# A change to a kernel

A Trainium2 kernel in raw Bass. Each change is traced through the code before it is run; then its result is given, and at the end why.

## The inputs

From the reference program:

~~~python
D_MODEL = 2048
BATCH = 1
SEQ = 256
DEPTH = 1
GDN_HEAD_DIM = 128
GDN_HEADS = D_MODEL // GDN_HEAD_DIM
GDN_WIDTH = GDN_HEADS * GDN_HEAD_DIM
CONV_K = 4
CHUNK = 64
SWA_HEAD_DIM = 64
SWA_Q_HEADS = D_MODEL // SWA_HEAD_DIM
SWA_KV_HEADS = SWA_Q_HEADS // 8
SWA_Q_WIDTH = SWA_Q_HEADS * SWA_HEAD_DIM
SWA_KV_WIDTH = SWA_KV_HEADS * SWA_HEAD_DIM
WINDOW = 128
N_BRANCH = 2
D_FF = 4 * D_MODEL
PROJ_SIZES = (3 * GDN_WIDTH, GDN_WIDTH, GDN_HEADS, GDN_HEADS, SWA_Q_WIDTH, SWA_KV_WIDTH, SWA_KV_WIDTH, N_BRANCH * D_MODEL)
D_IN = 3 * GDN_WIDTH + GDN_WIDTH + 2 * GDN_HEADS + SWA_Q_WIDTH + 2 * SWA_KV_WIDTH + N_BRANCH * D_MODEL
NORM_EPS = 1e-6
kernel_name = "hybrid_gdn_swa_gated_parallel_trunk"
_drawn_inputs = setup_inputs
def setup_inputs(seed: int = 0) -> dict:
    key = jax.random.key(seed)
    ks = jax.random.split(key, 16)
    f32 = jnp.float32
    nrm = lambda k, shape, scale: jax.random.normal(k, shape, f32) * scale
    dt = jnp.exp(jax.random.uniform(ks[5], (DEPTH, GDN_HEADS), f32, np.log(1e-3), np.log(1e-1)))
    return {
        "x": jax.random.normal(ks[0], (BATCH, SEQ, D_MODEL), f32),
        "norm1_g": 1.0 + nrm(ks[1], (DEPTH, D_MODEL), 0.02),
        "w_in": nrm(ks[2], (DEPTH, D_MODEL, D_IN), D_MODEL ** -0.5),
        "conv_w": nrm(ks[3], (DEPTH, CONV_K, 3 * GDN_WIDTH), CONV_K ** -0.5),
        "a_log": jnp.log(jax.random.uniform(ks[4], (DEPTH, GDN_HEADS), f32, 1.0, 16.0)),
        "dt_bias": dt + jnp.log(-jnp.expm1(-dt)),
        "gdn_norm_g": 1.0 + nrm(ks[6], (DEPTH, GDN_HEAD_DIM), 0.02),
        "attn_sinks": nrm(ks[7], (DEPTH, SWA_Q_HEADS), 0.5),
        "w_branch_gdn": nrm(ks[8], (DEPTH, GDN_WIDTH, D_MODEL), GDN_WIDTH ** -0.5),
        "w_branch_swa": nrm(ks[9], (DEPTH, SWA_Q_WIDTH, D_MODEL), SWA_Q_WIDTH ** -0.5),
        "w_out": nrm(ks[10], (DEPTH, D_MODEL, D_MODEL), D_MODEL ** -0.5),
        "norm2_g": 1.0 + nrm(ks[11], (DEPTH, D_MODEL), 0.02),
        "w_ff_up": nrm(ks[12], (DEPTH, D_MODEL, D_FF), D_MODEL ** -0.5),
        "w_ff_down": nrm(ks[13], (DEPTH, D_FF, D_MODEL), D_FF ** -0.5),
        "final_norm_g": 1.0 + nrm(ks[14], (D_MODEL,), 0.02),
    }
def setup_inputs(seed=0):
    import zlib
    import numpy as np
    out = dict(_drawn_inputs(seed))
    spreads = {}
    factors = {'norm1_g': 4.347,
     'gdn_norm_g': 8.0,
     'attn_sinks': 142.203,
     'norm2_g': 12.745,
     'final_norm_g': 21.416}
    for name, (base, spread) in spreads.items():
        noise = np.random.default_rng([zlib.crc32(name.encode()), seed]).standard_normal(out[name].shape)
        drawn = base * np.exp(spread * noise) if base else spread * noise
        out[name] = jnp.asarray(drawn.astype(out[name].dtype))
    for name, factor in factors.items():
        out[name] = (out[name] * factor).astype(out[name].dtype)
    return out
~~~

## The kernel

This version passes the check below. Parts that the changes do not touch are left out, as marked.

~~~python
from contextlib import ExitStack
import concourse.bass as bass
from concourse import mybir
import numpy as np
ALU = mybir.AluOpType
ACT = mybir.ActivationFunctionType
F32 = mybir.dt.float32
F32R = mybir.dt.float32r
U32 = mybir.dt.uint32
AX_X = mybir.AxisListType.X
P = 128
T = 256
NT = T // P
D = 2048
KT = D // P
DFF = 4 * D
NB = 512
HG = 4
NG = 4
C = 64
NCH = T // C
U = NT * HG
HQ = 8
CK = 2
CPO = KT // CK
# ... lines 26 to 67 left out
PAIRS, QUADS = HQ // 2, HQ // 4
SWA_MIXED, SWA_TURN = (2, 18), (13, 29)
Q = 32
UP_T, UP_HI, UP_LO = range(0, 8), 10, 13
PAIR_T, PAIR_HI, PAIR_LO = range(0, 8), (10, 12), (12, 14)
# ... lines 73 to 79 stand in the diff
            return where.enter_context(nc.sbuf_tensor(name, shape, dt))
        def sem(name):
            return ctx.enter_context(nc.semaphore(name))
        masks = sb("masks_sb", [P, 4 * P + 16 * C])
        colp = sb("colp_sb", [P, 48 * 4 + 2 * KT + 3])
# ... lines 85 to 93 left out
        xres = sb("xres", [P, NT, D])
        kT = sb("kT", [P, 4, T])
        vs = sb("vs", [P, NT, 4 * C])
        with ExitStack() as first:
            wba = sb("wba", [P, 2 * NB], F32R, first)
        with ExitStack() as mixers:
            og_hi = sb("og_hi", [P, KT, T], F32R, mixers)
            og_lo = sb("og_lo", [P, KT, T], F32R, mixers)
            with ExitStack() as gdn:
                rawg = sb("rawg", [P, 4, NT, NB], where=gdn)
                cT = sb("cT", [P, HG, T], where=gdn)
                vb = sb("vb", [P, NT, NB], where=gdn)
                kn = sb("kn", [P, NT, NB], where=gdn)
                qn = sb("qn", [P, NT, NB], where=gdn)
                kq = sb("kq", [P, HG, NCH * P], where=gdn)
                zs = sb("zs", [P, HG, T], where=gdn)
                mats = sb("mats", [P, 7, U, C], where=gdn)
                solve = sb("solve", [P, U, 2, C], where=gdn)
                S = sb("S", [P, HG, P], where=gdn)
                scall = sb("scall", [P, 9 * 32], where=gdn)
                scg = sb("scg", [P, 9 * U], where=gdn)
                cwg = sb("cwg", [P, 3, HG, 4], where=gdn)
                rg = sb("rg", [P, 5, 8], where=gdn)
            with ExitStack() as swa:
                os_hi = sb("os_hi", [P, KT, T], F32R, swa)
                os_lo = sb("os_lo", [P, KT, T], F32R, swa)
                gb = sb("gb", [P, NT, NB], where=swa)
                qTs = sb("qTs", [P, 4, T], where=swa)
                dist = sb("dist_sb", [P, 4 * P], where=swa)
                sbuf_s = sb("sbuf_s", [P, 4, 3 * P], where=swa)
                prob = sb("prob", [P, 4, 2 * P], where=swa)
                probT = sb("probT", [P, 4, 2 * P], where=swa)
                prob32 = sb("prob32", [P, 8 * P], where=swa)
                keyed = sb("keyed", [P, 8 * P], where=swa)
                rmax = sb("rmax", [P, HQ, 2], where=swa)
                negm = sb("negm", [P, HQ, 2], where=swa)
                lsum = sb("lsum", [P, HQ, 2], where=swa)
                esink = sb("esink", [P, HQ, 2], where=swa)
        with ExitStack() as mlp:
            act_hi = sb("act_hi", [P, 32, T], F32R, mlp)
            act_lo = sb("act_lo", [P, 32, T], F32R, mlp)
            rbuf = sb("rbuf", [P, 2, NT, NB], where=mlp)
            nat = sb("nat", [P, NT, D], where=mlp)
            fgain = sb("fgain_sb", [P, D], where=mlp)
        acc = ctx.enter_context(nc.psum_tensor("acc", [P, 2, NT, NB], F32))
        J = ctx.enter_context(nc.psum_tensor("J", [P, 4, NB], F32))
        ident, tri, chunk_ones, ones = (masks[:, i * P:(i + 1) * P] for i in range(4))
# ... lines 141 to 146 stand in the diff
        k_bounce, q_bounce, v_bounce, o_bounce = (
            nc.dram_tensor(f"{i}_bounce", (P, U * P), F32, kind="Internal").ap() for i in "kqvo")
        p_bounce = nc.dram_tensor("p_bounce", (P, 8 * P), F32, kind="Internal").ap()
        keyed_q = keyed[:].rearrange("k (r w t i) -> k w t r i", r=P // Q, w=4, t=NT)
        last_cut = prob32[:].rearrange("k (w n) -> k w n", w=4)
        k_rows, q_rows = (xres[:, t, 0:U * P] for t in range(NT))
# ... lines 153 to 160 left out
        def row_scale(k, t):
            return stat[:, 16 + 2 * k + t:17 + 2 * k + t]
        Q_SCALE, GATE_SCALE = 3, 4
# ... lines 164 to 177 left out
        def head(a, c, hd):
            return a[:, (c * HG + hd) * C:(c * HG + hd + 1) * C]
        def by_chunk(a, hd):
            return a.rearrange("p (c n) -> p c n", c=NCH)[:, :, hd * C:(hd + 1) * C]
        def halves():
            return [(slice(ck * C, ck * C + C), slice((1 - ck) * C, (2 - ck) * C)) for ck in range(2)]
# ... lines 184 to 192 left out
        def by_quarter(a):
            return a.rearrange("p (q m i) -> p m q i", q=P // Q, m=HG)
        def by_head(a):
            return a.rearrange("p (m q i) -> p m q i", q=P // Q, m=HG)
# ... lines 197 to 200 left out
        def unit(rows, u):
            return rows.rearrange("p (q u i) -> p u q i", q=P // Q, u=U)[:, u]
        def of_unit(a):
            return a.rearrange("p (q i) -> p q i", q=P // Q)
        def o_rows(g):
            return xres[:, 1, U * P:] if g < NG - 1 else rawg[:, ITEM_V].rearrange("p t n -> p (t n)")
# ... lines 207 to 209 left out
            m, par = divmod(hd, 2)
            return J[:, 1, (2 + m) * P:(3 + m) * P] if par else J[:, 2, m * P:(m + 1) * P]
        def og_head(og, g, hd):
            return og[:, g * HG + hd].rearrange("p (c a j) -> p c a j", c=NCH, j=Q)
        def o_turned(g, m, par):
# ... lines 215 to 220 stand in the diff
        def scu(kind):
            return scg[:, kind * U:(kind + 1) * U]
        def wide(a, n):
            return a.unsqueeze(2).broadcast_to([a.shape[0], a.shape[1], n])
# ... lines 225 to 235 left out
        X_COLS = (slice(0, NB // 2), slice(NB // 2, NB), *(slice(i * NB, (i + 1) * NB) for i in range(1, 4)))
        ident_in, colp_in = sem("ident_in"), sem("colp_in")
        first_in = [sem(f"first_in{c}") for c in range(2)]
        first_hi, first_lo, first_turn = (sem(n) for n in ("first_hi", "first_lo", "first_turn"))
        params_in, x_in, x_back, raw_in = sem("params_in"), [sem(f"x_in{i}") for i in range(5)], [sem(f"x_back{i}") for i in range(4)], [sem(f"raw_in{i}") for i in range(RING)]
        hi_ready, lo_ready, chunk_used = sem("hi_ready"), sem("lo_ready"), sem("chunk_used")
        ssq_x, sum_link, sum_ready, half_ready, r_x = (
            sem(n) for n in ("ssq_x", "sum_link", "sum_ready", "half_ready", "r_x"))
        turn_T, turn_hi, turn_lo = sem("turn_T"), sem("turn_hi"), sem("turn_lo")
        wba_ready, ba_done, baT_ready, ba_T, ba_link, ba_act = (
            sem(n) for n in ("wba_ready", "ba_done", "baT_ready", "ba_T", "ba_link", "ba_act"))
        g_ready, decay_done, sc_ready = sem("g_ready"), sem("decay_done"), sem("sc_ready")
        rawg_done, cw_ready, par_ready = sem("rawg_done"), sem("cw_ready"), sem("par_ready")
        front_out, front_in, front_T = sem("front_out"), sem("front_in"), sem("front_T")
        k_T32, k_out, k_in, q_T32, q_out, q_in = (sem(n) for n in ("k_T32", "k_out", "k_in", "q_T32", "q_out", "q_in"))
        v_T32, v_out, v_in, o_T32, o_out, o_in = (sem(n) for n in ("v_T32", "v_out", "v_in", "o_T32", "o_out", "o_in"))
        conv_0, conv_tap, tanh_done, silu_done = (
            sem(n) for n in ("conv_0", "conv_tap", "tanh_done", "silu_done"))
        vb_done, nsq_done, nssq_done, nr_link, nr_done, norm_done = (
            sem(n) for n in ("vb_done", "nsq_done", "nssq_done", "nr_link", "nr_done", "norm_done"))
        inv_link, beta_done, beta_rows = sem("inv_link"), sem("beta_done"), sem("beta_rows")
        nq_done = sem("nq_done")
        rows_rhs, rows_done, arg_done, exp_done, mask_done = (
            sem(n) for n in ("rows_rhs", "rows_done", "arg_done", "exp_done", "mask_done"))
        kk_done, kqp_done, kqm_done, at_ready, x0_link, xu_link, u0_ready, bt_ready, vpass, w_ready, zpass, inv_done, solve_set = (
            sem(n) for n in ("kk_done", "kqp_done", "kqm_done", "at_ready", "x0_link", "xu_link", "u0_ready", "bt_ready", "vpass", "w_ready", "zpass", "inv_done", "solve_set"))
        qt_done, qt_copied = sem("qt_done"), sem("qt_copied")
        s_ready, p1_done, rh_done, p2_done, vo_done, vq_done, o_done, p3_done = (
            sem(n) for n in ("s_ready", "p1_done", "rh_done", "p2_done", "vo_done", "vq_done", "o_done", "p3_done"))
        osq_done, ossq_done, or_done, on_done, og_hi_done, og_lo_done = (
            sem(n) for n in ("osq_done", "ossq_done", "or_done", "on_done", "og_hi_done", "og_lo_done"))
        kv_a, kv_d, kv_T, kT_done, sq_a, sq_d = (sem(n) for n in ("kv_a", "kv_d", "kv_T", "kT_done", "sq_a", "sq_d"))
# ... lines 268 to 273 stand in the diff
        gate_done, merged, merge_link = sem("gate_done"), sem("merged"), sem("merge_link")
        relu_done, relu_sq, up_T, act_hi_done, act_lo_done = (
            sem(n) for n in ("relu_done", "relu_sq", "up_T", "act_hi_done", "act_lo_done"))
        x_added, y_dve, y_act, y_out = sem("x_added"), sem("y_dve"), sem("y_act"), sem("y_out")
        half_used, half_added, nat_ready, nat_link = (sem(n) for n in ("half_used", "half_added", "nat_ready", "nat_link"))
        block = ctx.enter_context(nc.Block())
        @block.sync
        def _(sp):
            def x_part(n):
                cols = X_COLS[n]
                sp.dma_start(xres[:, :, cols], x[:, :, cols]).then_inc(x_in[n], 16)
# ... lines 285 to 292 left out
            def front_write(k):
# ... lines 294 to 297 left out
                sp.dma_start(bounce[k % 2], slot(n)).then_inc(front_out, 16)
            def front_read(k):
# ... lines 300 to 304 left out
                kept = bounce[k % 2].rearrange("(q j) (t p f) -> j p t q f", j=Q, t=NT, p=P // Q)
                for p in range(P // Q):
                    for t in range(NT):
                        sp.dma_start(fronts[k % 3 % 2][p * Q:(p + 1) * Q].rearrange("j (t q f) -> j t q f", t=NT, q=P // Q)[:, t],
                                     kept[:, p, t]).then_inc(front_in, 16)
            def quarters(dst, kept, done):
                for to in range(P // Q):
                    sp.dma_start(dst[to * Q:(to + 1) * Q].rearrange("i (r f) -> i r f", r=P // Q),
                                 kept.rearrange("(r i) (p f) -> i p r f", i=Q, p=P // Q)[:, to]).then_inc(done, 16)
# ... lines 314 to 356 left out
                    for i in range(RING):
                        sp.wait_ge(lo_ready, RING * q + (i - RING + 1))
                        sp.dma_start(raw[:, i], weights[bass.ds(RING * q + i, 1)].rearrange(
                            "a p n -> p (a n)")).then_inc(raw_in[i], 16)
            first_swa = OUT_MIX1 * CPO // RING
# ... lines 362 to 367 stand in the diff
                        sp.wait_ge(p_T32, n + 1)
                        sp.dma_start(p_bounce, prob32[:]).then_inc(p_out, 16)
                    if c == CPO * n + SP_PROB[1]:
                        sp.wait_ge(p_out, 16 * (n + 1))
                        if n:
                            sp.wait_ge(pv_done, n)
# ... lines 374 to 379 stand in the diff
            stream(last_mixed // RING, OUT_FF * CPO // RING)
            sp.dma_start(fgain[:], fgain_d).then_inc(dist_in, 16)
            stream(OUT_FF * CPO // RING, N_CHUNKS // RING)
            for t in range(NT):
                for n, w in enumerate(Y_DVE):
# ... lines 385 to 388 left out
        def _(pe):
            mm, tr = nc.tensor.matmul, nc.tensor.transpose
            def product(par, t, aT_hi, aT_lo, c, k, first, last):
                kt = c * CK + k
                w, tok, o = slice(k * NB, (k + 1) * NB), slice(t * P, (t + 1) * P), acc[:, par, t]
# ... lines 394 to 404 left out
            def opening():
                def part(k, aT, w, start=False):
                    for t in range(NT):
                        ins = mm(acc[:, 0, t], aT[:, k, t * P:(t + 1) * P], w[:, k // CK, k % CK * NB:(k % CK + 1) * NB],
# ... lines 409 to 416 left out
                bank(0, 0, xres)
                for c in range(2):
# ... lines 419 to 427 left out
                    bank(0, c + 1, xres)
                    pe.wait_ge(hi_ready, c + 1)
                    part(k + 1, hT_hi, w_hi)
                    if c == 1:
                        bank(0, 3, xres)
# ... lines 433 to 465 left out
            def rows(half):
                return slice(half * C, half * C + C)
            def spread(even, odd, lhs, rhs, done):
                for a in range(U // 2):
                    for b, bank in enumerate((even, odd)):
                        for ck in range(2):
                            r, to = rows(ck), rows(ck ^ b)
                            ins = mm(J[to, bank, a * C:(a + 1) * C], lhs[r, 2 * a + b], rhs[r, 2 * a + b],
# ... lines 474 to 553 left out
            def turn_q(j):
                pe.wait_ge(sq_a, j + 1)
                pe.wait_ge(sq_d, j + 1)
                for m in range(HG):
                    for t in range(NT):
                        ins = tr(J[:, m, (2 + t) * P:(3 + t) * P],
                                 xres[:, t, j * NB + m * P:j * NB + (m + 1) * P], ident)
                ins.then_inc(q_T, 1)
            def values(n):
                j = n // QUADS
                if n < LAST_QUAD:
                    pe.wait_ge(p_in, 16 * (P // Q) * (n + 1))
                    pe.wait_ge(prev_cut, n + 1)
                pe.wait_ge(os_lo_done, min(n, LAST_QUAD - 1))
                at = 3 * P if n < LAST_QUAD else 2 * P
                for a in range(2):
                    for t in range(NT):
                        for s in range(t + 1):
                            for pb in range(2):
                                w = 2 * a + pb
                                o = J[pb * C:(pb + 1) * C, 2 * a + t, at:at + P]
                                if n == LAST_QUAD:
                                    turned = last_cut[:, w, s * P:(s + 1) * P] if t else prob[:, w, 0:P]
                                elif t:
                                    turned = probT[:, w, s * P:(s + 1) * P]
                                else:
                                    o, turned = o.rearrange("d (r i) -> d r i", i=Q), keyed_q[:, w, 0]
                                ins = mm(o, vs[:, s, j * C:(j + 1) * C], turned, start=(s == 0), stop=(s == t))
                ins.then_inc(pv_done, 1)
            def scores(n):
                j, q = divmod(n, QUADS)
                for a in range(2):
                    for pb in range(2):
                        r = slice(pb * C, pb * C + C)
                        mm(J[:, 2 * a + pb, 0:P], qTs[r, 2 * q + a, 0:P], kT[r, j, 0:P], start=True, stop=True)
                        ins = mm(J[:, 2 * a + pb, P:3 * P], qTs[r, 2 * q + a, P:T], kT[r, j], start=True, stop=True)
                ins.then_inc(score_done, 1)
# ... lines 591 to 594 left out
                            ins = tr(J[:, 2 * t + a, pb * P:(pb + 1) * P], prob[:, 2 * a + pb, t * P:(t + 1) * P], ident)
                ins.then_inc(p_T, 1)
            def swa_step(h, j):
                if j == 0 and h == 0:
                    turn_q(0)
# ... lines 600 to 607 stand in the diff
                            pe.wait_ge(bias_done, 2 * n)
                        scores(n)
                    if h == SWA_TURN[q]:
                        if n == LAST_QUAD:
# ... lines 612 to 621 stand in the diff
                    pe.wait_ge(wba_ready, 2)
                    for kt in range(KT):
                        w = slice(kt * 64, (kt + 1) * 64)
                        o = J[0:64, 1, 0:T]
                        mm(o, wba[:, w], hT_hi[:, kt, :], start=(kt == 0), stop=False)
# ... lines 627 to 642 left out
            def turning_x(c):
                for i in ((), (), (4,), (5,), (6,), (7,), (), ())[c]:
                    pe.wait_ge(x_in[i // 2 + 1], 16)
                    bank(0, i, xres)
                pe.wait_ge(turn_lo, c + 1)
            def turn_last(k, filled, value):
                def job(h):
                    if h == 4:
                        pe.wait_ge(filled, value)
                        for b in range(2):
                            bank(k, 6 + b, xres)
# ... lines 654 to 678 left out
            free5 = [[(rawg_done, 15)], [(rawg_done, 16)], [(kv_a, 1), (kv_d, 1)],
                     [(sq_a, 1), (sq_d, 1)], [(sq_a, 2), (sq_d, 2)]]
# ... lines 681 to 686 left out
            pe.wait_ge(sq_a, 3)
            pe.wait_ge(sq_d, 3)
            def mix1(j):
                c0 = j * (2 * CPO) + OUT_MIX1 * CPO
                output(c0, 1, hT_hi, hT_lo, [(gate_done, j)], lambda h: swa_step(h, j), h0=0)
                output(c0 + CPO, 0, og_hi, og_lo, [(sq_a, 4), (sq_d, 4), (merged, j)], lambda h: swa_step(h, j), h0=16)
# ... lines 693 to 700 left out
            for j in range(4):
# ... lines 702 to 704 left out
                output(c0 + CPO, 0, os_hi, os_lo, [(merged, j + 4), (os_lo_done, 4 * QUADS)])
# ... lines 706 to 732 left out
        def _(act):
            A = nc.scalar.activation
            def split(q, k):
# ... lines 736 to 741 left out
                A(w_hi[:, slot], raw[:, slot], ACT.Copy).then_inc(hi_ready, 1)
# ... lines 743 to 786 left out
            def norm_squares(g):
                act.wait_ge(k_in, 16 * (P // Q) * (g + 1))
# ... lines 789 to 793 left out
            def q_squares(g):
                act.wait_ge(q_in, 16 * (P // Q) * (g + 1))
# ... lines 796 to 798 left out
            def gdn_step(h, g):
# ... lines 800 to 831 left out
                if h == ACT_VB:
                    act.wait_ge(v_in, 16 * (P // Q) * (g + 1))
                    act.wait_ge(nr_done, g + 1)
                    act.wait_ge(silu_done, 4 * g + 3)
                    for u in range(U):
                        ins = A(of_unit(vb3[:, u]), unit(v_rows, u), ACT.Copy, scale=scu(BHALF)[:, u:u + 1])
# ... lines 838 to 843 left out
                if h == ACT_SOLVE:
                    act.wait_ge(inv_done, LEVELS * g + (LEVELS - 1))
                    A(solve[:, 0::2, 0], uq[:, 0::2], ACT.Copy)
                    for r, at in halves():
                        ins = A(solve[r, 1::2, 0], uq[at, 1::2], ACT.Copy)
# ... lines 849 to 854 left out
                if h == ACT_QT:
                    act.wait_ge(qt_done, g + 1)
                    qt = [J[:, bank, 0:U * C // 2].rearrange("p (a c) -> p a c", c=C) for bank in (3, 2)]
                    A(solve[:, 0::2, 1], qt[0], ACT.Copy)
                    for r, at in halves():
                        ins = A(solve[r, 1::2, 1], qt[1][at], ACT.Copy)
                    ins.then_inc(qt_copied, 1)
                for c in range(NCH):
                    if h == ACT_VO[c]:
                        act.wait_ge(p2_done, NCH * g + (c + 1))
                        A(VO[:, 0:2 * P], J[:, 1, 0:2 * P], ACT.Copy).then_inc(vo_done, 1)
                        if c == 0:
                            A(vU[:, 0:2 * P], J[:, 3, 0:2 * P], ACT.Copy).then_inc(o_done, 1)
                        else:
                            A(VO[:, 2 * P:4 * P], J[:, 3, 0:2 * P], ACT.Copy).then_inc(vq_done, 1)
# ... lines 870 to 876 left out
            def og_step(h, g):
                if g >= 0 and h == OG_AT[g]:
                    act.wait_ge(o_in, 16 * (P // Q) * (g + 1))
                    for b in range(2):
                        for par in range(2):
                            ins = A(og_head(og_hi, g, 2 * b + par), o_turned(g, b, par), ACT.Copy, scale=gdn_gain)
                        ins.then_inc(og_hi_done, 1)
            def take_q(j):
                act.wait_ge(q_T, j + 1)
                A(qTs[:, 0:2].rearrange("p a (t q) -> p a t q", t=NT), spare(0).rearrange("p a (t q) -> p a t q", t=NT),
                  ACT.Copy).then_inc(qT_a, 1)
            def take_values(n):
                act.wait_ge(pv_done, n + 1)
                act.wait_ge(bias_done, min(2 * n + 6, 4 * PAIRS))
# ... lines 891 to 893 left out
                for a in range(2):
                    ins = A(os_hi[:, 2 * n + a].rearrange("p (t q) -> p t q", t=NT), J[:, 2 * a:2 * a + 2, at:at + P], ACT.Copy)
                ins.then_inc(os_hi_done, 1)
            def swa_step(h, j):
                if j == 0 and h == 0:
                    take_q(0)
# ... lines 900 to 912 left out
                for q in range(QUADS):
                    n = QUADS * j + q
                    if h == OS_HI[q] and n > 1:
                        take_values(n - 2)
                    if h == SWA_TURN[q]:
                        if n == LAST_QUAD:
# ... lines 919 to 926 stand in the diff
            A(part[:, 0, 0:1], stat[:, 4:5], ACT.Copy)
            def first_split(c, k, landed, done):
                w = slice(k * NB, (k + 1) * NB)
                act.wait_ge(landed, 16)
                A(w_hi[:, c, w], raw[:, c, w], ACT.Copy).then_inc(done, 1)
# ... lines 932 to 942 left out
            def decay_step(h):
                if h < 2 * 2 * 4 and h % 2 == 0:
# ... lines 945 to 949 left out
                    A(nat1[:, t, w], xres[:, t, w], ACT.Square, accum_out=part[:, t, i:i + 1]).then_inc(ssq_x, 1)
                if h == 17:
                    act.wait_ge(params_in, 64)
                    A(wba_hi, w_ba_sb, ACT.Copy).then_inc(wba_ready, 1)
# ... lines 954 to 963 left out
                if h == 32:
# ... lines 965 to 967 left out
                    A(fl(DCOL), J[:, 1, 0:32], ACT.Copy)
# ... lines 969 to 977 left out
            def window(q0, jobs):
                for n in range(4):
                    def ops(n=n):
# ... lines 981 to 984 left out
                        if n == ITEM_Z:
                            for ck in range(2):
                                for par in range(2):
                                    r, to = halves()[ck][0], halves()[par][1]
                                    for t in range(NT):
                                        ins = A(z_units[to, 4 * t + 2 * ck:4 * t + 2 * ck + 2],
                                                acc[r, n % 2, t].rearrange("p (m a e) -> p a m e", m=2, a=2)[:, par],
                                                ACT.Copy, scale=row_scale(0, t)[r])
                        else:
                            for t in range(NT):
                                ins = A(by_quarter(rawg[:, n, t]), by_head(acc[:, n % 2, t]), ACT.Copy,
                                        scale=row_scale(0, t))
# ... lines 997 to 1011 left out
            def kv_step(h):
# ... lines 1013 to 1015 left out
                if h == 66:
                    act.wait_ge(kv_T, 1)
                    for b in range(2):
                        ins = A(kT[:, 2 * b:2 * b + 2], J[:, b].rearrange("p (a t) -> p a t", a=2), ACT.Copy)
                    ins.then_inc(kT_done, 1)
            for n in range(5):
                def ops(n=n):
                    if n == 0:
                        act.wait_ge(k_out, 16 * NG)
                        A(kdup[:, 0].rearrange("p (k d c) -> p k d c", k=4, d=2),
                          acc[:, 0, 0, 0:T].rearrange("p (k c) -> p k c", k=4).unsqueeze(2).broadcast_to([P, 4, 2, C]), ACT.Copy,
# ... lines 1027 to 1033 stand in the diff
            def gate(par, k):
                def ops():
                    if not isinstance(k, int) or k > 0:
                        act.wait_ge(merged, k)
                    for t in range(NT):
                        ins = A(gb[:, t], acc[:, par, t], ACT.Tanh, scale=row_scale(GATE_SCALE, t))
# ... lines 1040 to 1064 left out
            def relu(p, par, k, skip):
                def ops():
# ... lines 1067 to 1070 left out
                    for t in range(NT):
                        ins = A(rbuf[:, p, t], acc[:, par, t], ACT.Relu, scale=row_scale(1, t))
                    ins.then_inc(relu_done, 1)
                return ops
            def up_job(p, kt, cnt):
                def job(h):
                    if h == UP_HI:
                        act.wait_ge(up_T, cnt)
                        A(act_hi[:, bass.ds(kt, 4), :], turned_up(p).rearrange("p (a t) -> p a t", a=4), ACT.Copy).then_inc(act_hi_done, 1)
# ... lines 1080 to 1097 left out
            for t in range(NT):
                for i, w in enumerate(LAST):
                    act.wait_ge(half_added, 2 * t + i + 1)
                    A(rbuf[:, 0, t, i * NB // 2:(i + 1) * NB // 2], xres[:, t, w], ACT.Square, scale=D ** -0.5,
# ... lines 1102 to 1104 left out
                for i, w in enumerate(Y_ACT):
                    if i:
                        act.wait_ge(nat_link, 2 * t + 1)
                    A(nat[:, t, w], nat[:, t, w], ACT.Copy, scale=row_scale(2, t)).then_inc(y_act, 1)
# ... lines 1109 to 1111 left out
        def _(dve):
            V = nc.vector
            tt, ts, stt = V.tensor_tensor, V.tensor_scalar, V.scalar_tensor_tensor
# ... lines 1115 to 1167 left out
            def take_front(n, g):
                k = 3 * g + n
                dve.wait_ge(front_in, 16 * 8 * (k + 1))
                V.transpose(front(n).rearrange("p m (b j) -> p b m j", j=Q),
                            fronts[n % 2].rearrange("p (b m i) -> p b m i", m=HG, i=Q)).then_inc(front_T, 1)
            def back_turn(a, n, done):
                V.transpose(slot(n).rearrange("p (r u i) -> p r u i", r=P // Q, u=U),
                            a.rearrange("p (u r j) -> p r u j", r=P // Q, u=U)).then_inc(done, 1)
            def gdn_step(h, g):
                if h == DVE_CW:
                    V.tensor_copy(cwg[:], conv_w[:, :, bass.ds(g * HG, HG), :]).then_inc(cw_ready, 1)
# ... lines 1179 to 1214 left out
                if h == DVE_ROWS:
                    dve.wait_ge(rows_done, g + 1)
                    tt(mat(M_V), J[:, 2].rearrange("p (u c) -> p u c", u=U), wide(scu(DCOL), C), ALU.subtract).then_inc(x0_link, 1)
                    dve.wait_ge(x0_link, g + 1)
                    ts(mat(M_X), mat(M_V), 0.0, None, ALU.min)
                    ts(mat(M_U), mat(M_V), 0.0, None, ALU.max).then_inc(arg_done, 1)
                if h == DVE_NK:
                    dve.wait_ge(nsq_done, 2 * g + 1)
                    ts(rg[:, 0], rg[:, 0], 1.0, 4 * EPS, ALU.mult, ALU.add).then_inc(nssq_done, 1)
                    dve.wait_ge(nssq_done, g + 1)
                    V.reciprocal(rg[:, 4], rg[:, 0]).then_inc(inv_link, 1)
# ... lines 1226 to 1264 left out
                for c in range(NCH):
# ... lines 1266 to 1281 left out
                    if h == DVE_S[c]:
                        dve.wait_ge(p3_done, 3 * g + (c + 1))
                        if c == 0:
                            V.tensor_copy(S[:, 0::2], J[:, 2, 0:2 * P].rearrange("p (m e) -> p m e", m=2))
                            V.tensor_copy(S[:, 1::2], J[:, 1, 2 * P:4 * P].rearrange("p (m e) -> p m e", m=2)).then_inc(s_ready, 1)
# ... lines 1287 to 1302 left out
                if h == DVE_OT:
                    dve.wait_ge(on_done, g + 1)
                    V.transpose(o_turning.rearrange("p (q u j) -> p q u j", q=P // Q, u=U),
                                vU.rearrange("p (u q i) -> p q u i", q=P // Q, u=U)).then_inc(o_T32, 1)
# ... lines 1307 to 1316 left out
            def take_q(j):
                dve.wait_ge(q_T, j + 1)
                V.tensor_copy(qTs[:, 2:4].rearrange("p a (t q) -> p a t q", t=NT),
                              spare(1).rearrange("p a (t q) -> p a t q", t=NT)).then_inc(qT_d, 1)
            def take_values(n):
# ... lines 1322 to 1326 left out
                ins.then_inc(os_lo_done, 1)
            def cut_step(n):
                if 0 <= n < LAST_QUAD:
                    dve.wait_ge(p_in, 16 * (P // Q) * (n + 1))
# ... lines 1331 to 1333 left out
                    prev, cut = (probT[:, :, i * P:(i + 1) * P].rearrange("p w (r i) -> p w r i", i=Q) for i in range(2))
                    own = dist[:, 3 * P:4 * P].rearrange("p (r i) -> p r i", i=Q).unsqueeze(1).broadcast_to([P, 4, P // Q, Q])
# ... lines 1336 to 1338 left out
            def swa_step(h, j):
                if j == 0 and h == 0:
                    take_q(0)
                for i in range(PAIRS):
                    pair, a = slice(2 * i, 2 * i + 2), i % 2
                    two = slice(2 * a, 2 * a + 2)
                    if h == BIAS[i]:
                        dve.wait_ge(score_done, QUADS * j + i // 2 + 1)
# ... lines 1347 to 1354 left out
                        ins.then_inc(bias_done, 1)
                        dve.wait_ge(bias_done, PAIRS * j + (i + 1))
                        tt(sbuf_s[:, two, P:2 * P], sbuf_s[:, two, P:2 * P], sbuf_s[:, two, 2 * P:3 * P], ALU.max).then_inc(pick_link, 1)
                        dve.wait_ge(pick_link, PAIRS * j + (i + 1))
                        V.tensor_reduce(rmax[:, pair], sbuf_s[:, two, 0:2 * P].rearrange("p s (a k) -> p s a k", a=2), AX_X,
                                        ALU.max).then_inc(max_link, 1)
                        dve.wait_ge(max_link, PAIRS * j + (i + 1))
                        for n in (2 * i, 2 * i + 1):
                            ins = ts(negm[:, n], rmax[:, n], sinks[:, j * HQ + n:j * HQ + n + 1], -1.0, ALU.max, ALU.mult)
                        ins.then_inc(negm_done, 1)
                for i in range(PAIRS):
                    pair, a = slice(2 * i, 2 * i + 2), i % 2
                    if h == PNORM[i]:
# ... lines 1368 to 1370 left out
                        V.reciprocal(lsum[:, pair], lsum[:, pair]).then_inc(l_link, 1)
                        dve.wait_ge(l_link, j * HQ + (2 * i + 2))
                        for pb in range(2):
                            for t, keys in ((0, slice(0, P)), (1, slice(P, 2 * P))):
                                ins = ts(prob[:, 2 * a + pb, keys], prob[:, 2 * a + pb, keys], lsum[:, 2 * i + pb, t:t + 1], None,
                                         ALU.mult)
                        ins.then_inc(prob_done, 1)
                for q in range(QUADS):
                    n = QUADS * j + q
                    if h == OS_LO[q] and n > 1:
                        take_values(n - 2)
                    if h == SWA_TURN[q]:
# ... lines 1383 to 1390 left out
                            tt(cut[:, :, :, 0:P], turned, cut[:, :, :, P:2 * P], ALU.subtract).then_inc(prev_cut, 1)
                        else:
                            dve.wait_ge(prob_done, 2 * n + 2)
                            if n:
                                dve.wait_ge(p_out, 16 * n)
# ... lines 1396 to 1402 stand in the diff
                dve.wait_ge(ssq_x, 4 * k + 8)
                V.tensor_reduce(stat[:, 0:2], part[:, :, 0:4], AX_X, ALU.add).then_inc(sum_link, 1)
                dve.wait_ge(sum_link, k + 1)
                ts(stat[:, 0:2], stat[:, 0:2], 1.0 / D, EPS, ALU.mult, ALU.add).then_inc(sum_ready, 1)
            def turn_last(k, then=None):
# ... lines 1408 to 1413 left out
            def quarter(dst, src, n):
                to, at = divmod(n, P // Q)
                return V.transpose(
                    dst[to * Q:(to + 1) * Q].rearrange("p (a t q n) -> p q t a n", a=4, t=NT, q=P // Q)[:, at],
                    src[at * Q:(at + 1) * Q].rearrange("p t (a q n) -> p q t a n", a=4, q=P // Q)[:, to])
            def turn_pair(k, j, filled, value):
                def job(h):
                    if h == PAIR_T[0]:
                        dve.wait_ge(filled, value)
                    if h in PAIR_T:
                        for n in range(2 * PAIR_T.index(h), 2 * PAIR_T.index(h) + 2):
                            ins = quarter(J[:, (2 * j) % 4:(2 * j) % 4 + 2].rearrange("p b n -> p (b n)"),
                                          xres[:, :, j * NB:(j + 1) * NB], n)
# ... lines 1427 to 1453 left out
            def decay_step(h):
# ... lines 1455 to 1459 left out
                if h == 20:
                    dve.wait_ge(ba_done, 1)
                    V.tensor_copy(baT, J[0:64, 1, 0:T]).then_inc(baT_ready, 1)
                if h == 22:
                    dve.wait_ge(ba_T, 1)
                    for t in range(NT):
                        ins = ts(ba[:, t * 32:(t + 1) * 32], J[:, 0, t * 32:(t + 1) * 32], row_scale(0, t), None, ALU.mult)
# ... lines 1467 to 1471 left out
                    ts(mx, a2, 0.0, None, ALU.max).then_inc(ba_link, 1)
# ... lines 1473 to 1477 left out
                    ts(flat(BETA), tb, 0.5, 0.5, ALU.mult, ALU.add)
                    ts(flat(BHALF), tb, 0.25, 0.25, ALU.mult, ALU.add).then_inc(ba_link, 1)
                    dve.wait_ge(g_ready, 1)
                    for ck in range(2):
                        ts(flat(CHDEC0 + ck), flat(G), chunk_sel[:, ck:ck + 1], None, ALU.mult).then_inc(g_ready, 1)
                if h == 32:
# ... lines 1484 to 1486 left out
                    V.memset(S[:, 0:2], 0.0).then_inc(og_lo_done, 2)
                    V.memset(S[:, 2:4], 0.0).then_inc(o_done, NCH)
                    stt(out=flat(K_OUT), in0=flat(K_OUT), scalar=-1.0, in1=flat(BETA), op0=ALU.mult, op1=ALU.mult
                        ).then_inc(ba_link, 1)
                if h == 34:
                    dve.wait_ge(ba_act, 6)
                    dve.wait_ge(ba_link, 7)
                    V.tensor_copy(sc_decay.rearrange("p (t a) h -> p t a h", a=2),
                                  sc[:, CHDEC0:CHDEC1 + 1].rearrange("p a t h -> p t a h"))
                    for par in range(2):
                        for ck in range(2):
# ... lines 1498 to 1500 left out
                            V.tensor_copy(dst[to[0], 0:Q_OUT], of[:, 0:Q_OUT])
                            ins = V.tensor_copy(dst[to[1], Q_OUT], of[:, Q_OUT])
# ... lines 1503 to 1527 left out
            for n in range(5):
                def ops(n=n):
                    if n == 0:
                        dve.wait_ge(k_out, 16 * NG)
                        ts(kdup[:, 1].rearrange("p (k d c) -> p k d c", k=4, d=2),
                           acc[:, 0, 1, 0:T].rearrange("p (k c) -> p k c", k=4).unsqueeze(2).broadcast_to([P, 4, 2, C]),
# ... lines 1534 to 1540 stand in the diff
            for j in range(4):
# ... lines 1542 to 1548 stand in the diff
                    ins.then_inc(merged, 1)
                output(q, lambda h, j=j: swa_step(h, j), lambda: None, h0=0)
                output(q + 2, lambda h, j=j: swa_step(h, j), read(q + 4, merge), h0=16)
            def last_values(h):
                if h == OS_LO[0]:
                    take_values(LAST_QUAD - 1)
                    take_values(LAST_QUAD)
            for j in range(4):
                q = j * 4 + OUT_MIX2 * 2
                def merge(j=j):
                    dve.wait_ge(gate_done, j + 5)
                    for t in range(NT):
                        ins = stt(out=gb[:, t], in0=gb[:, t], scalar=1.0, in1=acc[:, 0, t], op0=ALU.add, op1=ALU.mult)
                    ins.then_inc(merge_link, 1)
                    dve.wait_ge(merge_link, j + 1)
                    dst = xres[:, :, j * NB:(j + 1) * NB]
# ... lines 1565 to 1567 left out
            def add_x(col, back=None):
                def make(par):
                    def ops():
                        if back is not None:
                            dve.wait_ge(x_back[back], 16)
                        for t in range(NT):
                            dst = xres[:, t, col]
                            ins = tt(dst, dst, acc[:, par, t], ALU.add)
# ... lines 1576 to 1582 left out
            def square(p, k):
                def ops():
                    dve.wait_ge(relu_done, k)
                    for t in range(NT):
                        ins = stt(out=rbuf[:, p, t], in0=acc[:, 1 - p, t], scalar=row_scale(1, t), in1=rbuf[:, p, t],
# ... lines 1588 to 1622 left out
            V.tensor_reduce(stat[:, 0:2], part[:, :, 0:3], AX_X, ALU.add).then_inc(sum_link, 1)
            dve.wait_ge(sum_link, 3)
            ts(stat[:, 2:4], stat[:, 0:2], 1.0 / D, EPS, ALU.mult, ALU.add).then_inc(sum_link, 1)
            for t in range(NT):
                dve.wait_ge(half_used, t + 1)
                for w in LAST:
                    tt(xres[:, t, w], xres[:, t, w], acc[:, 1 - (FF_DOWN - 1) % 2, t, w.start - 3 * NB:w.stop - 3 * NB],
                       ALU.add).then_inc(half_added, 1)
                dve.wait_ge(half_added, 2 * t + 2)
                for w in LAST:
                    tt(nat[:, t, w], xres[:, t, w], fgain[:, w], ALU.mult).then_inc(nat_link, 1)
# ... lines 1634 to 1640 left out
                for w in Y_DVE:
                    ts(nat[:, t, w], nat[:, t, w], row_scale(2, t), None, ALU.mult).then_inc(y_dve, 1)
        @block.gpsimd
        def _(pool):
            tt, ts = nc.gpsimd.tensor_tensor, nc.gpsimd.tensor_scalar
# ... lines 1646 to 1652 left out
            pool.dma_start(masks[:, P:], masks_d[:, P:]).then_inc(params_in, 16)
# ... lines 1654 to 1657 left out
            for k, f in ((Q_SCALE, 0.125), (GATE_SCALE, 0.5)):
                ts(stat[:, 16 + 2 * k:18 + 2 * k], stat[:, 16:18], f, None, ALU.mult).then_inc(r_x, 1)
            def group(g):
# ... lines 1661 to 1664 left out
                tt(mat(M_B0), wide(scu(G), C), over(tri64, U), ALU.mult).then_inc(rows_rhs, 1)
# ... lines 1666 to 1670 left out
                tt(mat(M_B0), wide(scu(BETA), C), over(eye64, U), ALU.mult).then_inc(rows_rhs, 1)
                pool.wait_ge(mask_done, 5 * g + 3)
                tt(mat(M_U), mat(M_B1), over(nup1, U), ALU.mult).then_inc(mask_done, 1)
                tt(mat(M_V), mat(M_V), wide(scu(BETA), C), ALU.mult).then_inc(mask_done, 1)
# ... lines 1675 to 1686 left out
            for b in range(4):
                pool.wait_ge(turn_T, CPO + 2 * b + 2)
                cols = slice(b * NB, (b + 1) * NB)
                pool.dma_start(xres[:, :, cols], x[:, :, cols]).then_inc(x_back[b], 16)
            row_factor(1)
            pool.wait_ge(dist_in, 32)
            for i in range(3):
                pool.wait_ge(x_added, 9 + i)
                w = slice(i * NB, (i + 1) * NB)
                tt(nat[:, :, w], xres[:, :, w], over(fgain[:, w], NT), ALU.mult).then_inc(nat_ready, 1)
# ... lines 1697 to 1735 left out
        for base in (D, 0, 2 * D, 3 * D):
# ... lines 1737 to 1740 left out
    for base, w in ((gt0, a["w_branch_gdn"][0]), (gt0 + D, a["w_branch_swa"][0])):
# ... lines 1742 to 1776 left out
~~~

## The check

Each version is built for the chip and then run in the instruction-level simulator with its race detector on. The run must end, and the outputs must be finite and agree with the reference within bounds. A version can fail by a data race, a semaphore race, a deadlock, NaN or inf, wrong values, a read of memory that it has not written, or a refusal by the build. The simulator fills memory that was never written with NaN and refuses most reads of bytes that still belong to an earlier tile. The race detector takes semaphore waits and drains, with what follows from them, as order. Queue order serves between TensorE's matmuls and transposes, except in the row-tile case below; on another engine it does not order a compute instruction's write after an earlier compute instruction's read, whatever the distance. It also counts as data races, when nothing orders them, two engines on one PSUM bank and 32-partition quadrant, reads included; two matmuls from different row tiles of one tiling mode into one bank and quadrant; and two Pool instructions in which different Q7 cores both read or both write the same 16 partitions, the cores being counted from each operand's start partition. A wait on an engine's compute instruction covers its earlier compute instructions. Most reads of SBUF or PSUM bytes last written under another tensor's name are refused, padding included.

## Change 1, to the kernel above

~~~diff
--- before.py
+++ after.py
@@ -73,7 +73,7 @@
 BIAS, EXPS, PNORM = (2, 5, 18, 21), (4, 7, 20, 23), (8, 11, 24, 27)
 OS_HI, OS_LO = (8, 24), (9, 25)
 CUT, LAST_QUAD = (26, 10), 4 * (HQ // 4) - 1
-SP_PROB = (14, 17)
+SP_PROB, SP_QUERY = (14, 17), (10, 13)
 def hybrid_trunk(nc, x, weights, w_ba, colp_d, rowp_d, masks_d, dist_d, fgain_d, out):
     with ExitStack() as ctx:
         def sb(name, shape, dt=F32, where=ctx):
@@ -141,6 +141,7 @@
         (tri64, eye64, upi, up, nlow1, nup1, *levels) = (
             masks[:, 4 * P + i * C:4 * P + (i + 1) * C] for i in range(16))
         up_level, low_level = levels[:LEVELS], levels[LEVELS:]
+        query = masks[:, 4 * P:4 * P + 16 * C]
         fronts = [a[:, 12:16].rearrange("p a t -> p (a t)").bitcast(F32) for a in (og_hi, og_lo)]
         bounce = [nc.dram_tensor(f"bounce{i}", (P, NT * NB), F32, kind="Internal").ap() for i in range(2)]
         q_acc, q_tanh = (xres[:, t, KT * C:].rearrange("p (h t) -> p h t", h=HG) for t in range(NT))
@@ -215,6 +216,12 @@
             return o_rows(g).rearrange("p (b a c m j) -> p b m c a j", b=2, a=2, c=NCH, m=2)[:, 1 - par, m]
         uq = zs2[:, 0:U * C].rearrange("p (u c) -> p u c", u=U)
         osq = [mat(i).rearrange("p (h a) c -> p h (a c)", h=HG) for i in (M_KQ, M_AT)]
+        def query_cols(t, j):
+            cols = xres[:, t, j * NB:(j + 1) * NB]
+            return cols.rearrange("q (p m i) -> q m p i", p=P // Q, m=4) if j else cols.rearrange(
+                "q (m p i) -> q m p i", p=P // Q, m=4)
+        def query_src(t, n):
+            return acc[:, n % 2, t].rearrange("q (m p i) -> q m p i", p=P // Q, m=4)
         def by_parity(a):
             return a.rearrange("p (a b) c -> p b a c", b=2)
         level_out = J[:, 0:2, 0:U * C // 2].rearrange("p b (a c) -> p b a c", c=C)
@@ -268,6 +275,7 @@
         dist_in, q_T, qT_a, qT_d = (sem(n) for n in ("dist_in", "q_T", "qT_a", "qT_d"))
         score_done, bias_done, pick_link, max_link, negm_done, exps_done = (
             sem(n) for n in ("score_done", "bias_done", "pick_link", "max_link", "negm_done", "exps_done"))
+        q_sent, q_landed, q_turned = sem("q_sent"), sem("q_landed"), sem("q_turned")
         p_T32, p_out, p_in = sem("p_T32"), sem("p_out"), sem("p_in")
         p_T, pT_copied, own_cut, prev_cut, pv_done, l_link, prob_done = (sem(n) for n in ("p_T", "pT_copied", "own_cut", "prev_cut", "pv_done", "l_link", "prob_done"))
         os_hi_done, os_lo_done = sem("os_hi_done"), sem("os_lo_done")
@@ -362,6 +370,22 @@
             groups(RING, RING * first_swa + SP_DIST)
             sp.wait_ge(og_lo_done, 2 * NG + 2)
             sp.dma_start(dist[:], dist_d).then_inc(dist_in, 16)
+            def turn_queries(c):
+                for j in range(1, 4):
+                    if c == 2 * CPO * (j - 1) + SP_QUERY[0]:
+                        if j == 1:
+                            sp.wait_ge(sq_a, 4)
+                            sp.wait_ge(sq_d, 4)
+                        sp.dma_start(bounce[j % 2].rearrange("q (t n) -> q t n", t=NT), xres[:, :, j * NB:(j + 1) * NB]).then_inc(q_sent, 16)
+                    if c == 2 * CPO * (j - 1) + SP_QUERY[1]:
+                        sp.wait_ge(q_sent, 16 * j)
+                        if j > 1:
+                            sp.wait_ge(q_turned, j - 1)
+                        kept = bounce[j % 2].rearrange("(q j) (t p f) -> j p t q f", j=Q, t=NT, p=P // Q)
+                        for p in range(P // Q):
+                            for t in range(NT):
+                                sp.dma_start(query[p * Q:(p + 1) * Q].rearrange("j (t q f) -> j t q f", t=NT, q=P // Q)[:, t],
+                                             kept[:, p, t]).then_inc(q_landed, 16)
             def turn_probs(c):
                 for n in range(LAST_QUAD):
                     if c == CPO * n + SP_PROB[0]:
@@ -374,6 +398,7 @@
                         quarters(keyed, p_bounce, p_in)
             first_mixed, last_mixed = OUT_MIX1 * CPO, OUT_MIX2 * CPO + 2 * RING
             for c in range(RING * first_swa + SP_DIST, last_mixed):
+                turn_queries(c - first_mixed)
                 turn_probs(c - first_mixed)
                 sp.wait_ge(lo_ready, c - RING + 1)
                 sp.dma_start(raw[:, c % RING], weights[c]).then_inc(raw_in[c % RING], 16)
@@ -600,8 +625,10 @@
                 for q in range(QUADS):
                     n = QUADS * j + q
                     if h == SWA_MIXED[q]:
-                        pe.wait_ge(qT_a, j + 1)
-                        pe.wait_ge(qT_d, j + 1)
+                        pe.wait_ge(qT_a, 1)
+                        pe.wait_ge(qT_d, 1)
+                        if j:
+                            pe.wait_ge(q_turned, j)
                         if n > 1:
                             values(n - 2)
                         if n:
@@ -612,10 +639,6 @@
                             pe.wait_ge(prob_done, 2 * n + 2)
                             pe.wait_ge(os_lo_done, n - 1)
                             turn_probs()
-                        elif q == QUADS - 1:
-                            pe.wait_ge(bias_done, 2 * n + 2)
-                            pe.wait_ge(os_lo_done, n - 1)
-                            turn_q(j + 1)
             def decay_step(h):
                 if h == 19:
                     pe.wait_ge(params_in, 64)
@@ -919,8 +942,6 @@
                             act.wait_ge(p_T, 1)
                             A(prob[:, :, 0:P].rearrange("p (a b) q -> p a b q", a=2),
                               J[:, 0:2, 0:2 * P].rearrange("p a (b q) -> p a b q", b=2), ACT.Copy).then_inc(pT_copied, 1)
-                        elif q == QUADS - 1:
-                            take_q(j + 1)
             act.dma_start(masks[:, 0:P], masks_d[:, 0:P]).then_inc(ident_in, 16)
             act.dma_start(colp[:, 192:], colp_d[:, 192:]).then_inc(colp_in, 16)
             act.wait_ge(half_ready, 1)
@@ -1027,7 +1048,7 @@
                           scale=row_scale(0, 0))
                         A(vs[:, 0], acc[:, 0, 0, T:2 * T], ACT.Copy, scale=row_scale(0, 0)).then_inc(kv_a, 1)
                     else:
-                        A(xres[:, 0, (n - 1) * NB:n * NB], acc[:, n % 2, 0], ACT.Copy,
+                        A(query_cols(0, n - 1), query_src(0, n), ACT.Copy,
                           scale=row_scale(Q_SCALE, 0)).then_inc(sq_a, 1)
                 q = (OUT_SWA + n) * (CPO // RING)
                 output(q, kv_step, read(q + CPO // RING, ops), h0=16 * n)
@@ -1396,7 +1417,10 @@
                             V.transpose(prob32[:].rearrange("p (r u i) -> p r u i", r=P // Q, u=8),
                                         prob[:].rearrange("p w n -> p (w n)").rearrange("p (u r j) -> p r u j", r=P // Q, u=8)).then_inc(p_T32, 1)
                             if q == QUADS - 1:
-                                take_q(j + 1)
+                                dve.wait_ge(q_landed, 16 * NT * (P // Q) * (j + 1))
+                                dve.wait_ge(score_done, n + 1)
+                                V.transpose(qTs[:].rearrange("d m (b j) -> d b m j", j=Q),
+                                            query.rearrange("p (b m i) -> p b m i", m=4, i=Q)).then_inc(q_turned, 1)
                     if h == CUT[q]:
                         cut_step(n if q == 0 else n - 2)
             def row_sums(k):
@@ -1534,7 +1558,7 @@
                            row_scale(0, 1), None, ALU.mult)
                         ts(vs[:, 1], acc[:, 0, 1, T:2 * T], row_scale(0, 1), None, ALU.mult).then_inc(kv_d, 1)
                     else:
-                        ts(xres[:, 1, (n - 1) * NB:n * NB], acc[:, n % 2, 1], row_scale(Q_SCALE, 1), None,
+                        ts(query_cols(1, n - 1), query_src(1, n), row_scale(Q_SCALE, 1), None,
                            ALU.mult).then_inc(sq_d, 1)
                 q = (OUT_SWA + n) * (CPO // RING)
                 output(q, last_step, read(q + CPO // RING, ops), h0=16 * n)
@@ -1542,7 +1566,10 @@
                 q = j * 4 + OUT_MIX1 * 2
                 def merge(j=j):
                     dve.wait_ge(gate_done, j + 1)
-                    dve.wait_ge(q_T, j + 1)
+                    if j:
+                        dve.wait_ge(q_sent, 16 * j)
+                    else:
+                        dve.wait_ge(q_T, 1)
                     for t in range(NT):
                         ins = stt(out=xres[:, t, bass.ds(j * NB, NB)], in0=gb[:, t], scalar=1.0, in1=acc[:, 0, t],
                                   op0=ALU.add, op1=ALU.mult)
~~~

### Trace

**Step 1. Diff hunks.**
- `SP_QUERY = (10, 13)`: two chunk offsets on the sync queue.
- `query`: a view of `masks` columns 4P to 4P+1024, over tri64 through `levels`.
- `query_cols`, `query_src`: the query store is permuted for j > 0.
- New semaphores `q_sent`, `q_landed`, `q_turned`.
- `turn_queries(c)`: `xres` to `bounce[j % 2]` to `query`, for j = 1..3, called before `turn_probs`.
- TensorE: `qT_a`/`qT_d` are waited at 1, `q_turned` at j; `turn_q(j + 1)` and its `bias_done` and `os_lo_done` waits go.
- ScalarE: `take_q(j + 1)` goes; its store uses `query_cols`.
- VectorE: `take_q(j + 1)` becomes a transpose of `query` into `qTs`; its store is permuted.
- `merge(j)` waits `q_sent` 16j for j > 0, else `q_T` 1.

**Step 2. Do the indices give the old `qTs`?** The old path put feature m·128+d of a token at `qTs[d, m, token]`. The store takes feature m·128+p·32+i from `acc` and writes it at column p·128+m·32+i. The first DMA keeps (token, t, column). `kept` splits rows as (q j) and columns as (t p f), f being (m i). So `query[p*32+j]` at (t, q, m, i) holds token t·128+q·32+j, feature m·128+p·32+i. The 32×32 transpose per (p, b, m), with b = t·4+q, writes partition p·32+i, column b·32+j of `qTs[:, m]`. That is the old place. Width: 2·4·128 = 1024 = 16·64. For j = 0 both views are the same grouping, so `turn_q(0)` reads natural columns. `take_front` uses the same transpose access patterns, and both operands are SBUF fp32.

**Step 3. Are the `query` bytes dead?** The mask blocks serve the GDN part (`over(tri64, U)`, `over(nup1, U)`). The sync queue passes `sp.wait_ge(og_lo_done, 2 * NG + 2)` before `turn_queries`, then `sq_a` 4 and `sq_d` 4. VectorE's og_lo work comes after its use of the last group's matrices, and pool mask products feed it through `mask_done`. `ident` lies in columns 0 to P, outside. The printed SWA part biases with `dist`, not these masks. Some readers of the levels lie in left-out lines. The bytes are under the name `masks` before and after.

**Step 4. DRAM `bounce` reuse.** j = 1, 2, 3 use buffers 1, 0, 1. The last front reads are k = 10 and 11; `take_front` waited `front_in` on VectorE before its final `og_lo_done` increment, so the j = 1 write follows them. For j = 3 the write is at relative chunk 42; at 29 the queue passed `q_turned` 1, and VectorE made that increment after `q_landed` 128. The Trainium skill says placing two DMAs on one queue does not order them; here each read waits `q_sent` 16j first, so that closes.

**Step 5. Semaphore values.** Each j adds 16 to `q_sent`, and the next send follows a wait for the previous. Each j adds 8·16 = 128 to `q_landed`; VectorE waits `16 * NT * (P // Q) * (j + 1)` = 128, 256, 384 for j = 0, 1, 2. Can later loads fill an earlier count? The j = 2 loads wait `q_turned` 1, which follows the 128 wait. No mixing. `n == LAST_QUAD` takes the other branch, so no fourth turn is expected.

**Step 6. `xres` columns.** The j = 1 send waits `sq_a` 4 and `sq_d` 4, covering all stores. `merge(1)` overwrites columns 1 after `q_sent` 16, `merge(3)` after 48. `merge(0)` waits `q_T` 1, TensorE's read of columns 0. All three sends cover exactly the columns their merge overwrites.

**Step 7. `qTs` hazards.** VectorE's write at j = 0 follows `score_done` 2, both quads of j = 0; at j = 2, n = 5, it follows 6. TensorE reads for j = 1 wait `q_turned` 1. ScalarE's first write of `qTs[:, 0:2]` precedes scores through `qT_a` 1, so VectorE's overwrite is ordered through `score_done`. `query` is reloaded only after `q_turned`.

**Step 8. Waits lost with `turn_q(j + 1)`.** Could `values(n-2)`, issued before `bias_done` 2n, write a J bank while VectorE still reads quad n-1's scores? For n = 2, `values(0)` waits `os_lo_done` 0, which is trivial, and `prev_cut` 1. `cut_step(0)` runs at h = 26, after BIAS at 18 and 21 on VectorE, and a wait on a compute instruction covers its engine's earlier compute instructions. For n = 4, `values(2)` waits `os_lo_done` 2 and `prev_cut` 3; `cut_step(2)` is at h = 26 of j = 1, after quad 3's bias. For even n = 6 the same holds with `cut_step(4)`.

Are value reads by ScalarE and VectorE finished? `values(2)` needs `os_lo_done` 2, which is `take_values(1)` in quad 3. Its left-out lines presumably wait on the high copy, since a low part is formed from it. Then `scores(n)` still waits `bias_done` 2n. The removed `spare` reads took their bank use with them.

ScalarE's later exponentials write `prob`, which VectorE's transpose into `prob32` reads. `EXPS` needs the negated maxima, produced after that transpose on VectorE, so losing ScalarE's `q_T` wait exposes nothing printed.

**Step 9. Deadlock.** Relative chunks: sends at 10, 26, 42; loads at 13, 29, 45. At 10 the queue waits `sq_a` 4, whose producers need only chunks whose loads the queue has already issued. VectorE's `q_landed` 128 wait sits at h = 29 of j = 0, about chunk 14; the loads are issued before chunk 13's raw DMA and before the `p_T32` 1 wait at 14. That turn's `score_done` 2 comes from h = 18. At 29 the queue needs `q_turned` 1, from h = 29 of j = 0; `p_T32` 2, just before it in VectorE's queue, was already needed at 22. For j = 2 the wait for 384 meets loads at 45, and VectorE is then near chunk 46, with the queue running ahead by the ring. The loop ends at 72, so no trip is missed. No cycle.

**Step 10. Weighing.** No printed fault remains. The riskiest access is the DMA into `query` over the old masks, closed by `og_lo_done` 2·NG+2 with `sq_a` 4 and `sq_d` 4. Next is `values(0)` in the J banks, closed by `prev_cut`. Left-out mask readers and the lines of `take_values` keep some doubt, mainly toward a data race. The forecast is a pass.

Verdict before the run: it passes the check (chance of passing: 82 in 100).

### Result

The version passed the check.

## Why change 1 passed

A near version was refused by the build:

~~~text
AssertionError: ran out of SBUF while allocating tensor query (dt.float32[128, 1024]); need 4096B, have 1984B (base=227360, top=229344)
  line 1801, in kernel: program(nc, ap, y)
  line 1728, in program: hybrid_trunk(nc, ap["x"].rearrange("(t p) d -> p t d", p=P), ap["weights"], ap["w_ba"], ap["colp"], ap["rowp"],
  line 128, in hybrid_trunk: query = sb("query", [P, 8 * P], where=swa)
  line 80, in sb: return where.enter_context(nc.sbuf_tensor(name, shape, dt))
~~~

From that version to this one:

~~~diff
--- before.py
+++ after.py
@@ -74,5 +74,5 @@
 OS_HI, OS_LO = (8, 24), (9, 25)
 CUT, LAST_QUAD = (26, 10), 4 * (HQ // 4) - 1
-SP_PROB, SP_QUERY = (14, 17), (3, 11)
+SP_PROB, SP_QUERY = (14, 17), (10, 13)
 def hybrid_trunk(nc, x, weights, w_ba, colp_d, rowp_d, masks_d, dist_d, fgain_d, out):
     with ExitStack() as ctx:
@@ -126,5 +126,4 @@
                 prob32 = sb("prob32", [P, 8 * P], where=swa)
                 keyed = sb("keyed", [P, 8 * P], where=swa)
-                query = sb("query", [P, 8 * P], where=swa)
                 rmax = sb("rmax", [P, HQ, 2], where=swa)
                 negm = sb("negm", [P, HQ, 2], where=swa)
@@ -143,4 +142,5 @@
             masks[:, 4 * P + i * C:4 * P + (i + 1) * C] for i in range(16))
         up_level, low_level = levels[:LEVELS], levels[LEVELS:]
+        query = masks[:, 4 * P:4 * P + 16 * C]
         fronts = [a[:, 12:16].rearrange("p a t -> p (a t)").bitcast(F32) for a in (og_hi, og_lo)]
         bounce = [nc.dram_tensor(f"bounce{i}", (P, NT * NB), F32, kind="Internal").ap() for i in range(2)]
@@ -1421,5 +1421,5 @@
                                 dve.wait_ge(score_done, n + 1)
                                 V.transpose(qTs[:].rearrange("d m (b j) -> d b m j", j=Q),
-                                            query[:].rearrange("p (b m i) -> p b m i", m=4, i=Q)).then_inc(q_turned, 1)
+                                            query.rearrange("p (b m i) -> p b m i", m=4, i=Q)).then_inc(q_turned, 1)
                     if h == CUT[q]:
                         cut_step(n if q == 0 else n - 2)
~~~

The easiest break was space for the staged queries. The near version ran `query = sb("query", [P, 8 * P], where=swa)`: 1024 fp32 columns, 4096 B per partition. The message gives 1984 B free (229344 − 227360), so the build stopped 2112 B short. This version removes that line and puts `query = masks[:, 4 * P:4 * P + 16 * C]` in its place: the same 16·64 = 1024 columns, but a view of the existing `masks_sb`, so `swa` grows by nothing. The rule, room in SBUF, comes from the message.

The view brings its own risk, overwriting masks still in use. The sync queue passes `sp.wait_ge(og_lo_done, 2 * NG + 2)` and, at j = 1, `sq_a` 4 and `sq_d` 4 before loading `query`. Later loads wait `q_turned`, and VectorE reads only after `q_landed` 128, 256 or 384. `ident`, which later transposes use, lies in columns 0 to P. Some mask readers stand in left-out lines; the simulator's race detector reported none of them against these loads. The near version was never simulated, so its other differences are not run.

On a chip. No chip run of this version is shown, and a pass in the simulator leaves that open.

The trace in hindsight. Step 3 decided it, taking `query` as bytes of `masks` and ordering the loads after the GDN part. No step weighed space, the fault the near version met; step 1 saw the view, but nothing about space was drawn from it. Step 9's "The loop ends at 72" rests on `RING` and on the distance from `OUT_MIX1` to `OUT_MIX2`, neither printed; it is unproved, not shown false. Steps 3 and 8 also rest on left-out lines: the other mask readers, and the waits in `take_values`, guessed with "presumably". The recounts hold: loads at 13, 29 and 45, `q_landed` 128, 256 and 384, `bounce` buffers 1, 0, 1. The pass settles, for the simulator, the doubts about mask readers and `take_values`.

To carry over. When a staging buffer is added to a kernel near its SBUF limit, check whether it is a new tensor or a view; for a view of a dead tensor, find the wait that puts the first overwrite after the old bytes' last reader.
